# A change to a kernel

A Trainium2 kernel in raw Bass. Each change is traced through the code before it is run; then its result is given, and at the end why.

## The inputs

From the reference program:

~~~python
D_MODEL = 1024
BATCH = 1
SEQ = 256
DEPTH = 2
N_A = DEPTH // 2
N_B = DEPTH - N_A
GLA_HEADS = 4
GLA_QK = D_MODEL // 2
GLA_V = D_MODEL
GLA_HEAD_K = GLA_QK // GLA_HEADS
GLA_HEAD_V = GLA_V // GLA_HEADS
GATE_RANK = 16
GATE_TAU = 16.0
GLA_CHUNK = 64
GLA_IN = 2 * GLA_QK + 2 * GLA_V + GATE_RANK
SB_HEADS = 16
SB_HEAD_DIM = D_MODEL // SB_HEADS
BLOCK_Q = 128
D_FF = 4 * D_MODEL
DEEPNORM_ALPHA = (2.0 * DEPTH) ** 0.25
DEEPNORM_BETA = (8.0 * DEPTH) ** -0.25
LN_EPS = 1e-5
RMS_EPS = 1e-6
HEAD_DIM = 64
N_FOX_HEADS = D_MODEL // (2 * HEAD_DIM)
N_RET_HEADS = D_MODEL // (2 * HEAD_DIM)
FOX_WIDTH = N_FOX_HEADS * HEAD_DIM
RET_WIDTH = N_RET_HEADS * HEAD_DIM
MIX_WIDTH = FOX_WIDTH + RET_WIDTH
D_FF_2 = -(-8 * D_MODEL // (3 * 128)) * 128
CONV_WIDTH = 3
PLE_DIM = 256
Q_BLOCK = 128
RET_CHUNK = 128
ROPE_BASE = 10000.0
NORM_EPS = 1e-6
GN_EPS = 1e-5
IN_SIZES = (FOX_WIDTH, FOX_WIDTH, FOX_WIDTH, N_FOX_HEADS, RET_WIDTH, RET_WIDTH, RET_WIDTH, RET_WIDTH)
def setup_inputs(seed=0):
    out = dict(first_inputs(seed))
    for name, value in second_inputs(seed + 1).items():
        if name != "x":
            out[name + "_2"] = value
    return out
def setup_inputs(seed=0):
    import zlib
    import numpy as np
    out = dict(_drawn_inputs(seed))
    spreads = {}
    factors = {'gla_b_a': 4.48,
     'gla_norm_g': 8.0,
     'forget_bias_2': 25.52,
     'conv_b_2': 8.0,
     'ple_norm_w_2': 5.037}
    for name, (base, spread) in spreads.items():
        noise = np.random.default_rng([zlib.crc32(name.encode()), seed]).standard_normal(out[name].shape)
        drawn = base * np.exp(spread * noise) if base else spread * noise
        out[name] = __import__('jax').numpy.asarray(drawn.astype(out[name].dtype))
    for name, factor in factors.items():
        out[name] = (out[name] * factor).astype(out[name].dtype)
    return out
~~~

## The kernel

This version passes the check below. Parts that the changes do not touch are left out, as marked.

~~~python
import concourse.bass as bass
from concourse import mybir
from contextlib import ExitStack
import numpy as np
S = 256
D = 1024
NT = D // 128
FF = 4096
FF2 = 2816
DEPTH = 2
CW = 2048
N_UP = FF // 256
# ... lines 13 to 17 left out
GLA_H, SB_H, FOX_H, RET_H = 4, 16, 8, 8
# ... lines 19 to 27 left out
C_IN = [C_B2 + PER_B2 * n for n in range(DEPTH)]
# ... lines 29 to 33 left out
RAW, SPLIT = 6, 3
# ... lines 35 to 38 left out
PV = dict(ln_g=0, ln_b=32, b_a=64, gla_g=68, attn_w=70, ffn_w=86, ple_w=102, fin_w=118, conv_w=126,
          conv_b=126 + 6 * FT)
NPV = 126 + 8 * FT
CONST = dict(ident=0, ones=128, blk=384, tri=512, neg=640, scan=768, mask=1024, cos=1408, sin=1664, eps=1920, fold=1922)
NCONST = 1930
def build_program(nc, xT, xtok, lnp, wstream, wa1, wa2, wf, fbias, pT, params, consts, decay, out):
# ... lines 45 to 47 left out
    with ctx:
        def sb(name, shape, dt=f32):
            return ctx.enter_context(nc.sbuf_tensor(name, shape, dt))
        def sem(name):
            return ctx.enter_context(nc.semaphore(name))
        raw = sb("raw", [128, RAW, CW])
        whi = sb("whi", [128, SPLIT, CW], f32r)
        wlo = sb("wlo", [128, SPLIT, CW], f32r)
        hT = sb("hT", [128, NT, S])
        xs = sb("xs", [128, NT, 2, S], f32r)
        xhi, xlo = xs[:, :, 0, :], xs[:, :, 1, :]
# ... lines 59 to 68 left out
        pv = sb("pv", [128, NPV])
# ... lines 70 to 82 left out
        def par(name, i):
            return pv[:, PV[name] + i:PV[name] + i + 1]
# ... lines 85 to 95 left out
        yf, sqf, qf, kf, gf, hf = (flat(t) for t in (y, sq, qT, kT, gT, hT))
        wa2_sb = sqf[:, 1536:2048]
        rs = misc[:, 2048:3072]
        rs1 = misc[:, 2048:2304]
        dec = misc[:, 0:2048].rearrange("p (h s) -> p h s", h=RET_H)
        def wide(ap, n):
            return ap.unsqueeze(1).to_broadcast([ap.shape[0], n, ap.shape[1]])
        def pair(t, j):
            return t[:, 2 * j:2 * j + 2, :]
        def two(ap):
            return ap.rearrange("p (t s) -> p t s", t=2)
        acc = ctx.enter_context(nc.psum_tensor("acc", [128, NT, S], f32))
        ring = ctx.enter_context(nc.psum_tensor("ring", [128, 4, 512], f32))
        def bank(i):
            return ring[:, i, :]
        def acc_bank(i):
            return acc[:, 2 * i:2 * i + 2, :].rearrange("p t s -> p (t s)")
        def in_bank(j):
            return j if j < 4 else j % 2
        raw_in = [sem(f"raw_in{i}") for i in range(RAW)]
        hi_made, lo_made = sem("hi_made"), sem("lo_made")
        chunk_used = sem("chunk_used")
        gemm_free = sem("gemm_free")
        v_half = sem("v_half")
        const_in, wa1_in, par_in, dec_in, p_in = (sem(n) for n in ("const_in", "wa1_in", "par_in", "dec_in", "p_in"))
        x_in = [sem(f"x_in{q}") for q in range(4)]
        half_in, half_hi, half_lo = sem("half_in"), sem("half_hi"), sem("half_lo")
        zeros_made = sem("zeros_made")
        piece_in = [sem(f"piece_in{q}") for q in range(3)] + [raw_in[0]]
        piece_hi, piece_lo = sem("piece_hi"), sem("piece_lo")
        out_made, out_in = sem("out_made"), sem("out_in")
        acc_zero, acc_done, out_done = sem("acc_zero"), sem("acc_done"), sem("out_done")
        xh_made, x_made, h_made = sem("xh_made"), sem("x_made"), sem("h_made")
        y_made, mean_done, yc_made = sem("y_made"), sem("mean_done"), sem("yc_made")
        sq_made, var_done, rs_made = (sem(n) for n in ("sq_made", "var_done", "rs_made"))
        hid_cross, hid_sq, hid_hi, hid_lo = (sem(n) for n in ("hid_cross", "hid_sq", "hid_hi", "hid_lo"))
        a_cross, a_sum, g_cross, g_sum = (sem(n) for n in ("a_cross", "a_sum", "g_cross", "g_sum"))
        a_copied, conv_step, conv_made, gelu_made = (sem(n) for n in ("a_copied", "conv_step", "conv_made", "gelu_made"))
        prod_made, prod_hi, prod_lo = sem("prod_made"), sem("prod_hi"), sem("prod_lo")
        p_hi, p_lo, sig_made = sem("p_hi"), sem("p_lo"), sem("sig_made")
        wf_made, r_col_done, r_col_copied = sem("wf_made"), sem("r_col_done"), sem("r_col_copied")
        silu_made, sq_summed = sem("silu_made"), sem("sq_summed")
        z_scaled, gelu_scaled = sem("z_scaled"), sem("gelu_scaled")
# ... lines 139 to 145 stand in the diff
             "a1_done", "a1_copied", "gate_done", "ln", "cum", "exp", "kend", "dec", "attd", "attc", "attm",
             "ktd", "ktc", "ud", "st", "od", "sq", "var", "rs"))
        signs_made = sem("signs_made")
        s_z, s_abs, s_ln, s_sp, s_hi, s_L, s_lw, s_w, s_wm, s_o = (sem("sb_" + n) for n in ("z", "abs", "ln", "sp", "hi", "L", "lw", "w", "wm", "o"))
        wf_in = sem("wf_in")
        f_part, f_copied = sem("fox_part"), sem("fox_copied")
        f_log, f_logit, f_ln, f_cum, f_z, f_mx, f_e, f_p, f_td, f_tc, f_o = (
            sem("fox_" + n) for n in ("log", "logit", "lnf", "cum", "z", "mx", "e", "p", "td", "tc", "o"))
        r_swap, r_rdy, r_s, r_m, r_o, r_vs, r_vc, r_sq, r_var, r_rs = (
            sem("ret_" + n) for n in ("swap", "rdy", "s", "m", "o", "vs", "vc", "sq", "var", "rs"))
        def tok(t, half):
            return slice(t * D + half * 512, t * D + half * 512 + 512)
        def ln_bank(n, t, half):
            return acc_bank(2 * t + half) if n % 2 else bank(2 * t + half)
        def turn_bank(n, t, half):
# ... lines 161 to 168 stand in the diff
            return slice(q * 512, q * 512 + 512)
        def half(i):
            return slice(i * 1024, i * 1024 + 1024)
        def gains(n):
            return kf if n == 2 else sqf
        def sb_bank(h):
            return acc_bank(2 + h % 2) if h // 2 % 2 else bank(2 + h % 2)
        class Own:
            def __init__(self, eng, s):
                self.eng, self.s, self.n = eng, s, 0
            def mark(self, ins):
                self.n += 1
                ins.then_inc(self.s, 1)
# ... lines 182 to 188 left out
        def _(sp):
# ... lines 190 to 195 left out
            with sp.Fori(1, N_CHUNKS // RAW) as m:
                for j in range(RAW):
                    sp.wait_ge(lo_made, m * RAW + (j + 1 - RAW))
                    sp.dma_start(raw[:, j, :], wstream[m * RAW + j]).then_inc(raw_in[j], 16)
            for c in range(N_CHUNKS // RAW * RAW, N_CHUNKS):
                sp.wait_ge(lo_made, c + 1 - RAW)
# ... lines 202 to 210 left out
        def split_hi(act, c, m=0, per=RAW):
# ... lines 212 to 214 left out
            if c >= SPLIT:
                act.wait_ge(chunk_used, m * per + (c - SPLIT + 1))
            act.copy(whi[:, c % SPLIT, :], raw[:, c % RAW, :]).then_inc(hi_made, 1)
        def split_lo(dve, c, m=0, per=RAW):
            if c >= N_CHUNKS:
                return
            dve.wait_ge(hi_made, m * per + (c + 1))
            if c >= SPLIT:
                dve.wait_ge(chunk_used, m * per + (c - SPLIT + 1))
            dve.tensor_tensor(wlo[:, c % SPLIT, :], raw[:, c % RAW, :], whi[:, c % SPLIT, :].bitcast(f32),
                              ALU.subtract).then_inc(lo_made, 1)
        @block.tensor
        def _(pe):
            def three(o, l1, l2, r1, r2, start, stop, **kw):
# ... lines 229 to 243 stand in the diff
                            mm = three(outs[t], wh[:, w], wl[:, w], xhi[:, k, :], xlo[:, k, :], k == 0 and t == 0,
                                       k == NT - 1, skip_group_check=True)
                    mm.then_inc(chunk_used, 1)
                    return
                for t in range(2):
                    if t and between is not None:
                        between()
                    for k in range(NT):
                        w = slice(k * 256 + t * 128, k * 256 + t * 128 + 128)
                        mm = three(outs[t], wh[:, w], wl[:, w], xhi[:, k, :], xlo[:, k, :], k == 0, k == NT - 1)
                mm.then_inc(chunk_used, 1)
            def rows_wide(c, b, second, ts=(0, 1), X=None, before_second_bank=None):
                wh, wl = whi[:, c % SPLIT, :], wlo[:, c % SPLIT, :]
                pe.wait_ge(lo_made, c + 1)
                for t in ts:
                    at = slice(t * 128, t * 128 + 128)
                    if X is not None:
                        pe.wait_ge(x_made, 4 * X + 2 * t + second + 1)
                    if t and before_second_bank is not None:
                        pe.wait_ge(gemm_free, before_second_bank)
                    for i in range(4):
                        kk, w = 4 * second + i, slice(i * 512, i * 512 + 512)
                        mm = three(bank(b + t), xhi[:, kk, at], xlo[:, kk, at], wh[:, w], wl[:, w], kk == 0, kk == NT - 1,
                                   skip_group_check=True)
                    if second and t == 0:
                        mm.then_inc(v_half, 1)
                if 1 in ts:
                    mm.then_inc(chunk_used, 1)
            def second_gemm():
                for kk in range(NT):
                    if kk % 4 == 0:
                        pe.wait_ge(*((lo_made, 2) if kk else (half_lo, 1)))
# ... lines 276 to 280 left out
            def first_gemm():
# ... lines 282 to 284 left out
                for q in range(4):
                    pe.wait_ge(*((piece_lo, q + 1) if q < 3 else (lo_made, 1)))
                    pe.wait_ge(x_made, q + 1)
# ... lines 288 to 292 left out
                mm.then_inc(chunk_used, 1)
            def wide_gemm(c, b, x_need=None, mc=0, between=None):
                pe.wait_ge(lo_made, mc + (c + 1))
                wh, wl = whi[:, c % SPLIT, :], wlo[:, c % SPLIT, :]
                order = ([(k, t) for k in range(NT) for t in range(2)] if x_need is not None else
                         [(k, t) for t in range(2) for k in range(NT)])
                for k, t in order:
                    if x_need is not None and k % 2 == 0 and t == 0:
                        pe.wait_ge(x_made, 4 * x_need + k // 2 + 1)
# ... lines 302 to 304 left out
                    pe.matmul(bank(b + t)[:, 0:256], wl[:, w], xhi[:, k, :], start=k == 0, stop=False,
                              skip_group_check=True)
                    mm = pe.matmul(bank(b + t), wh[:, w], xs[:, k, :, :].rearrange("p a s -> p (a s)"), start=False,
                                   stop=k == NT - 1, skip_group_check=True)
                mm.then_inc(chunk_used, 1)
            def wide_half(c, X, t):
                at = slice(t * 128, t * 128 + 128)
                if t == 0:
                    pe.wait_ge(lo_made, c + 1)
                wh, wl = whi[:, c % SPLIT, :], wlo[:, c % SPLIT, :]
                for k in range(NT):
                    if k % 4 == 0:
                        pe.wait_ge(x_made, 4 * X + 2 * t + k // 4 + 1)
                    for f in range(2):
                        w, o = slice(k * 256 + f * 128, k * 256 + f * 128 + 128), two(bank(f))
                        pe.matmul(o[:, 0, at], wl[:, w], xhi[:, k, at], start=t == 0 and k == 0, stop=False,
                                  skip_group_check=True)
                        mm = pe.matmul(o[:, :, at], wh[:, w], xs[:, k, :, at], start=False, stop=k == NT - 1,
# ... lines 323 to 328 stand in the diff
                    w = slice(k * D + half * 512, k * D + half * 512 + 512)
                    at = slice(t * 128, t * 128 + 128)
                    pe.matmul(o, l1[:, k, at], wh[:, w], start=first and k == 0, stop=False, skip_group_check=True)
                    pe.matmul(o, l1[:, k, at], wl[:, w], start=False, stop=False, skip_group_check=True)
                    mm = pe.matmul(o, l2[:, k, at], wh[:, w], start=False, stop=last and k == 1, skip_group_check=True)
                return mm
            def busy(o, n):
                for _ in range(n):
                    pe.matmul(o, ident, cosT, start=True, stop=True, skip_group_check=True)
            def turn(n, t, src):
                for half in range(2):
                    pe.wait_ge(ln_h, 4 * n + 2 * t + half + 1)
                    for f in range(4):
                        at = t * D + half * 512 + f * 128
                        mm = pe.transpose(turn_bank(n, t, half)[:, f * 128:f * 128 + 128], src[:, at:at + 128], ident)
                    mm.then_inc(ln_T, 1)
            def last_two(n, a, b, src, early):
                (ca, *xa), (cb, *xb) = a, b
                for half in range(2):
                    rows_half(n, ca, 0, half, *xa, False, False)
                yield
                for half in range(2):
                    rows_half(n, cb, 0, half, *xb, False, True).then_inc(ln_acc, 1)
                for half in range(2):
                    mm = rows_half(n, ca, 1, half, *xa, False, False)
                mm.then_inc(chunk_used, 1)
                rows_half(n, cb, 1, 0, *xb, False, True).then_inc(ln_acc, 1)
# ... lines 356 to 368 stand in the diff
                pe.wait_ge(lo_made, c0 + 3)
                pe.wait_ge(x_made, 4 * X + 3)
                end = last_two(n, (c0 + 2, *x_of(2)), (c0 + 3, *x_of(3)), hf, early)
                next(end)
                pe.wait_ge(lo_made, c0 + 4)
                pe.wait_ge(x_made, 4 * X + 4)
                for _ in end:
                    pass
            def rows_product(n, c0, X, before_second, early):
                for j in range(2):
                    pe.wait_ge(lo_made, c0 + j + 1)
                    pe.wait_ge(x_made, 4 * X + j + 1)
# ... lines 381 to 386 left out
                    mm.then_inc(chunk_used, 1)
                rows_end(n, c0, X, early)
            def down(c, s, mc=0, last=False):
                pe.wait_ge(lo_made, mc + (c + 1))
# ... lines 391 to 398 left out
                mm.then_inc(chunk_used, 1)
# ... lines 400 to 450 left out
            def mlp(n, x_need, last_src, early):
                c0, free, h0, m1 = C_MLP[n], FREE[f"mlp{n}"], N_UP * n, 2 * n + 1
                def hid(i):
                    return hhi[:, i % 3, :, :], hlo[:, i % 3, :, :]
                def step(i, m=0):
                    cu = c0 + 2 * i - 1
                    if i > 1:
                        pe.wait_ge(gemm_free, m * 6 + (free + i - 1))
                    wide_gemm(cu, 2 * (i % 2), mc=m * 12)
                    if i == N_UP - 1:
                        return
                    pe.wait_ge(hid_lo, m * 6 + (h0 + i))
                    pe.wait_ge(lo_made, m * 12 + (cu + 2))
                    for t in range(2):
                        for half in range(2):
                            mm = rows_half(m1, cu + 1, t, half, *hid(i - 1), i == 1, False)
                    mm.then_inc(chunk_used, 1)
                wide_half(c0, x_need, 1)
                for i in range(1, 3):
                    step(i)
                with pe.Fori(0, (N_UP - 4) // 6) as m:
                    for i in range(3, 9):
                        step(i, m)
                step(N_UP - 1)
                pe.wait_ge(hid_lo, h0 + N_UP - 1)
                pe.wait_ge(lo_made, c0 + 2 * N_UP - 1)
                end = last_two(m1, (c0 + 2 * N_UP - 2, *hid(N_UP - 2)), (c0 + 2 * N_UP - 1, *hid(N_UP - 1)), last_src, early)
                next(end)
                pe.wait_ge(hid_lo, h0 + N_UP)
                pe.wait_ge(lo_made, c0 + 2 * N_UP)
                for _ in end:
                    pass
# ... lines 483 to 501 left out
            def score_pair(b0, b1, t, l, r):
# ... lines 503 to 505 left out
                m0 = pe.matmul(b0[:, 256:384], l[even, t, 128:256], r[even, t, 128:256], start=False, stop=False,
                               skip_group_check=True)
                m1 = pe.matmul(b1[:, 256:384], l[odd, t, 128:256], r[odd, t, 128:256], start=False, stop=False,
                               skip_group_check=True)
                return m0, m1
            def value_pair(t, col, W0, W1):
# ... lines 512 to 514 left out
                pe.matmul(o0[:, 128:256], v[:, 1, col:col + 64], W0[:, 256:384], start=False, stop=True,
                          skip_group_check=True)
                return pe.matmul(o1[:, 128:256], v[:, 1, col + 64:col + 128], W1[:, 256:384], start=False, stop=True,
                                 skip_group_check=True)
# ... lines 519 to 535 left out
            def turned_keys():
# ... lines 537 to 542 left out
                for t in range(2):
                    tok = slice(t * 128, t * 128 + 128)
# ... lines 545 to 569 left out
            def output(h):
                for e in range(2):
                    ec = h * 256 + e * 128
                    for t in range(2):
                        pe.matmul(acc[:, 2 * h + e, t * 128:t * 128 + 128], v[:, t, ec:ec + 128],
                                  attm[:, t, h * 128:h * 128 + 128], start=True, stop=False, skip_group_check=True)
                        for n in (2 * t, 2 * t + 1):
                            if n:
                                sc = (n - 1) * 1024 + ec
                                mm = pe.matmul(acc[:, 2 * h + e, n * 64:n * 64 + 64], misc[:, sc:sc + 128],
                                               qT[:, h, n * 64:n * 64 + 64], start=False, stop=True,
                                               skip_group_check=True)
# ... lines 582 to 619 left out
            def sb_sums(h):
                b = sb_bank(h)
                high, low = (sp_part(t, h) for t in (hhi, hlo))
# ... lines 623 to 628 left out
                pe.matmul(b[:, 128:256], neg_r, low[:, 256:384], start=False, stop=True,
                          skip_group_check=True).then_inc(s_lw, 1)
# ... lines 631 to 645 left out
            def out_rows(j, t):
                if t == 0:
                    pe.wait_ge(lo_made, C_SB_O + j + 1)
                    pe.wait_ge(x_made, 4 * 4 + j + 1)
                for half in range(2):
                    mm = rows_half(2, C_SB_O + j, t, half, xhi[:, 2 * j:2 * j + 2, :], xlo[:, 2 * j:2 * j + 2, :], j == 0, False)
                if t:
                    mm.then_inc(chunk_used, 1)
# ... lines 654 to 659 left out
            out_rows(1, 0)
            sb_sums(12)
            sb_sums(13)
            sb_values(5)
            pe.wait_ge(s_w, 14)
            out_rows(0, 1)
            sb_values(6)
            sb_sums(14)
            sb_sums(15)
# ... lines 669 to 675 stand in the diff
                    if L == 0:
                        pe.wait_ge(wf_made, 1)
                    pe.wait_ge(y_made, 4 * 3 * L + 4)
                    by_fours(wf_sb[:, L, :, :]).then_inc(f_part, 1)
                def forget_fold():
                    pe.wait_ge(f_copied, L + 1)
                    pe.matmul(acc[0:FOX_H, 1, :], fold, a1_sb, start=True, stop=True,
                              skip_group_check=True).then_inc(f_log, 1)
                def scale_column():
                    pe.wait_ge(rs_made, 3 * L + 1)
                    for t in range(2):
                        mm = pe.matmul(acc[:, 4, t:t + 1], rs1[:, t * 128:t * 128 + 128], ident[:, 0:1],
                                       start=(t == 0), stop=True, skip_group_check=True)
                    mm.then_inc(r_col_done, 1)
                def fox_scores(p):
# ... lines 691 to 696 left out
                    for part in range(4):
                        for h in (2 * p, 2 * p + 1):
                            b, r = bank(2 + h % 2), slice(64 * (h % 2), 64 * (h % 2) + 40)
                            q, k = qT[head(h), p, :], kT[head(h), p, :]
                            if part == 0:
                                pe.matmul(b[:, 0:128], q[:, 0:128], k[:, 0:128], start=True, stop=False,
                                          skip_group_check=True)
                            elif part == 1:
                                pe.matmul(b[:, 128:384], q[:, 128:256], k, start=False, stop=False,
                                          skip_group_check=True)
                            elif part == 2:
                                pe.matmul(b[:, 0:128], pick[r, h, :], cum_hl[r, 0:128], start=False, stop=False,
                                          skip_group_check=True)
                            else:
                                pe.matmul(b[:, 128:384], pick[r, h, :], cum_hl[r, :], start=False, stop=True,
                                          skip_group_check=True).then_inc(f_z, 1)
                def fox_turn(p):
                    for h in (2 * p, 2 * p + 1):
                        b, P = bank(2 + h % 2), sqf[:, (h % 2) * 384:(h % 2) * 384 + 384]
# ... lines 716 to 718 left out
                        pe.transpose(b[:, 256:384], P[:, 256:384], ident).then_inc(f_td, 1)
                def fox_values(p):
                    if p == 0:
                        pe.wait_ge(gemm_free, FREE[f"in{L}"] + 6)
                    pe.wait_ge(f_tc, FOX_H * L + 2 * p + 2)
                    value_pair(p, p * 128, sqf[:, 768:1152], sqf[:, 1152:1536]).then_inc(f_o, 2)
                for j in range(14):
                    if j >= 4:
                        if j not in (5, 11):
# ... lines 728 to 735 stand in the diff
                        squares_sum(3 * L, acc[:, 7, :])
                        forget_fold()
                    if j == 3:
                        scale_column()
                    if j >= 6 and j % 2 == 0:
                        fox_values((j - 6) // 2)
                    if 4 <= j < 12:
                        (fox_turn if j % 2 else fox_scores)((j - 4) // 2)
                for i in range(RET_H // 2 + 1):
# ... lines 745 to 763 left out
                def variances():
                    for e in range(2):
                        pe.wait_ge(r_sq, 2 * L + e + 1)
                        pe.wait_ge(x_made, 4 * (X + 1) + e + 1)
# ... lines 768 to 783 left out
        def _(act):
# ... lines 785 to 787 left out
            def x_high(X, src, waits):
                for j in range(4):
                    act.wait_ge(*waits(j))
                    act.copy(pair(xhi, j), src(j)).then_inc(xh_made, 1)
# ... lines 792 to 801 left out
            def power(r, psum, scale, eps):
                own.sync(act.activation(r, psum, ACT.Ln, bias=eps_col[eps], scale=scale))
                return act.activation(r, r, ACT.Exp, scale=-0.5)
            def inverse_root(n, psum, eps):
                act.wait_ge(var_done, n + 1)
                power(rs1, psum, 1 / D, eps).then_inc(rs_made, 1)
            def layer_norm(n, X, last=False):
                def scale(t):
                    act.wait_ge(ln_mean, 2 * n + t + 1)
                    st = ln_st[:, t, :]
                    own.sync(act.activation(gf[:, 0:1024], yf[:, t * D:t * D + D], ACT.Square, bias=st[:, 2:3],
# ... lines 813 to 835 stand in the diff
            def load_gb(n):
                act.dma_start(gains(n), lnp[n]).then_inc(gb_in, 16)
            def weighted_high(n, w, i0, j):
                act.wait_ge(y_made, 4 * n + j + 1)
                for t in (2 * j, 2 * j + 1):
                    ins = act.activation(xhi[:, t, :], hT[:, t, :], ACT.Copy, scale=par(w, i0 + t))
                ins.then_inc(xh_made, 1)
            def squares_of_h(n, last=False):
                squares(n, hT, y_made, 4 * n, last)
            def evacuate(c, n, dest, between, first_row, rows_done):
                for j in range(n):
                    split_hi(act, c + j + AHEAD)
                    row = j - first_row
                    if row in (1, 3):
                        b = j % 4 - 1
                        act.wait_ge(v_half, rows_done + row // 2 + 1)
                        act.copy(v_rows(0, row // 2), bank(b)).then_inc(gemm_free, 1)
                        act.wait_ge(chunk_used, c + j + 1)
                        act.copy(v_rows(1, row // 2), bank(b + 1)).then_inc(gemm_free, 1)
                    elif row not in (0, 2):
                        act.wait_ge(chunk_used, c + j + 1)
                        d, func, scale = dest(j)
                        act.activation(d, two(bank(j % 4)), func, scale=scale).then_inc(gemm_free, 1)
# ... lines 859 to 865 left out
            def mlp(n):
                c0, free, h0 = C_MLP[n], FREE[f"mlp{n}"], N_UP * n
                def crossed(c, i, m=0):
                    act.wait_ge(chunk_used, m * 12 + (c + 1))
                    act.copy(pair(qT, i % 3), cross_half(2 * (i % 2))).then_inc(hid_cross, 1)
                def high(i, m=0):
                    s = i % 3
                    act.wait_ge(hid_sq, m * 6 + (h0 + i + 1))
                    act.copy(hhi[:, s, :, :], pair(qT, s)).then_inc(hid_hi, 1)
                def step(i, m=0):
                    cu = c0 + 2 * i - 1
                    split_hi(act, cu + AHEAD, m, 12)
                    crossed(cu, i, m)
                    high(i, m)
                    split_hi(act, cu + 1 + AHEAD, m, 12)
                split_hi(act, c0 + AHEAD)
                crossed(c0, 0)
                high(0)
                for i in range(1, 3):
                    step(i)
                with act.Fori(0, (N_UP - 4) // 6) as m:
                    for i in range(3, 9):
                        step(i, m)
                step(N_UP - 1)
            def ffn(L):
# ... lines 891 to 902 left out
                def high(i, m=0):
                    s = i % 2
                    act.wait_ge(prod_made, m * 2 + (b + i + 1))
                    act.copy(hhi[:, s, :, :], two(gf[:, s * 512:s * 512 + 512])).then_inc(prod_hi, 1)
# ... lines 907 to 1169 left out
        def _(dve):
            own = Own(dve, dve_own)
            def x_low(X, src, js=range(4)):
                for j in js:
                    dve.wait_ge(xh_made, 4 * X + j + 1)
                    dve.tensor_tensor(pair(xlo, j), src(j), pair(xhi, j).bitcast(f32), ALU.subtract).then_inc(x_made, 1)
# ... lines 1176 to 1178 left out
            def layer_norm(n, X, last=False):
                dest = yf if last else hf
                def residual(t, half):
                    if t and half:
                        dve.wait_ge(chunk_used, (C_GLA_O + 4, C_MLP[0] + 2 * N_UP, C_SB_O + 4, C_MLP[1] + 2 * N_UP)[n])
                    else:
                        dve.wait_ge(ln_acc, 3 * n + 2 * t + half + 1)
                    return own.mark(dve.scalar_tensor_tensor(yf[:, tok(t, half)], hf[:, tok(t, half)], ALPHA,
                                                             ln_bank(n, t, half), ALU.mult, ALU.add,
                                                             accum_out=ln_st[:, t, half:half + 1]))
                def centre(t):
                    st = ln_st[:, t, :]
                    dve.tensor_scalar(st[:, 2:3], st[:, 0:1], st[:, 1:2], -1 / D, ALU.add, ALU.mult).then_inc(ln_mean, 1)
                    dve.wait_ge(ln_mean, 2 * n + t + 1)
                    return [own.mark(dve.scalar_tensor_tensor(hf[:, tok(t, half)], yf[:, tok(t, half)], st[:, 2:3],
                                                              gains(n)[:, half * 512:half * 512 + 512], ALU.add, ALU.mult))
                            for half in range(2)]
                def normed(t, half, centred):
                    own.need(centred)
                    if half == 0:
                        dve.wait_ge(ln_rs, 2 * n + t + 1)
# ... lines 1200 to 1215 stand in the diff
                dve.wait_ge(gb_in, 16 * (n + 1))
                residual(0, 0)
                own.need(residual(0, 1))
                c = centre(0)
# ... lines 1220 to 1243 stand in the diff
                    for t in (2 * j, 2 * j + 1):
                        ins = dve.scalar_tensor_tensor(xlo[:, t, :], hT[:, t, :], par(w, i0 + t),
                                                       xhi[:, t, :].bitcast(f32), ALU.mult, ALU.subtract)
                    ins.then_inc(x_made, 1)
            def sum_squares(n):
                dve.wait_ge(sq_made, 4 * n + 4)
                own.sync(dve.tensor_tensor(sq[:, 0:4, :], sq[:, 0:4, :], sq[:, 4:8, :], ALU.add))
                own.sync(dve.tensor_tensor(sq[:, 0:2, :], sq[:, 0:2, :], sq[:, 2:4, :], ALU.add))
                dve.tensor_tensor(sq[:, 0, :], sq[:, 0, :], sq[:, 1, :], ALU.add).then_inc(sq_summed, 1)
            def final_norm():
                for t in range(NT):
                    dve.wait_ge(y_made, 4 * 6 + t // 2 + 1)
                    n = own.mark(dve.tensor_scalar(kT[:, t, :], hT[:, t, :], par("fin_w", t), None, ALU.mult))
                own.need(n)
                dve.wait_ge(rs_made, 6 + 1)
                for j in range(4):
                    dve.tensor_tensor(pair(y, j), pair(kT, j), wide(rs1, 2), ALU.mult).then_inc(out_made, 1)
            def mlp(n):
                c0, free, h0 = C_MLP[n], FREE[f"mlp{n}"], N_UP * n
                def hidden(i, m=0):
                    s = i % 3
                    dve.wait_ge(hid_cross, m * 6 + (h0 + i + 1))
                    dve.tensor_tensor(pair(kT, s), main_half(2 * (i % 2)), pair(qT, s), ALU.add).then_inc(gemm_free, 1)
                    dve.wait_ge(gemm_free, m * 6 + (free + i + 1))
                    dve.scalar_tensor_tensor(pair(qT, s), pair(kT, s), 0.0, pair(kT, s), ALU.max,
                                             ALU.mult).then_inc(hid_sq, 1)
                    dve.wait_ge(hid_sq, m * 6 + (h0 + i + 1))
                    dve.wait_ge(hid_hi, m * 6 + (h0 + i + 1))
                    dve.tensor_tensor(hlo[:, s, :, :], pair(qT, s), hhi[:, s, :, :].bitcast(f32),
                                      ALU.subtract).then_inc(hid_lo, 1)
                def step(i, m=0):
                    cu = c0 + 2 * i - 1
                    split_lo(dve, cu + AHEAD, m, 12)
                    hidden(i, m)
                    split_lo(dve, cu + 1 + AHEAD, m, 12)
                split_lo(dve, c0 + AHEAD)
                hidden(0)
                for i in range(1, 3):
                    step(i)
                with dve.Fori(0, (N_UP - 4) // 6) as m:
                    for i in range(3, 9):
                        step(i, m)
                step(N_UP - 1)
# ... lines 1287 to 1296 left out
            def ffn(L):
# ... lines 1298 to 1300 left out
                def a_part(c, i, m=0):
                    s = i % 2
                    at, half = yf[:, 1024:1536], yf[:, 0:512]
# ... lines 1304 to 1308 left out
                def conv(i, m=0):
                    s = i % 2
                    dve.wait_ge(a_copied, m * 2 + (b + i + 1))
                    for step in range(3):
                        for t in range(2):
                            o = kf[:, s * 512 + t * 256:s * 512 + t * 256 + 256]
                            at = s * 516 + t * 258 + 2 - step
                            tile = m * 4 + (2 * i + t)
                            w = pv[:, bass.ds(tile + (PV["conv_w"] + (3 * L + 2 - step) * FT), 1)]
                            if step == 0:
                                bias = pv[:, bass.ds(tile + (PV["conv_b"] + L * FT), 1)]
                                ins = dve.tensor_scalar(o, qf[:, at:at + 256], w, bias, ALU.mult, ALU.add)
                            else:
                                ins = dve.scalar_tensor_tensor(o, qf[:, at:at + 256], w, o, ALU.mult, ALU.add)
# ... lines 1323 to 1339 left out
                def low(i, m=0):
                    s = i % 2
                    dve.wait_ge(prod_made, m * 2 + (b + i + 1))
                    dve.wait_ge(prod_hi, m * 2 + (b + i + 1))
                    dve.tensor_tensor(hlo[:, s, :, :], two(gf[:, s * 512:s * 512 + 512]), hhi[:, s, :, :].bitcast(f32),
                                      ALU.subtract).then_inc(prod_lo, 1)
# ... lines 1346 to 1386 left out
            for h in range(GLA_H):
                s = slice(h * 256, h * 256 + 256)
                last = dve.tensor_tensor_scan(b4[:, s], scanm, yf[:, s], 0.0, ALU.mult, ALU.add)
# ... lines 1390 to 1406 left out
            for L in range(DEPTH):
                w = pv[:, PV["attn_w"] + 8 * L:PV["attn_w"] + 8 * L + 8].unsqueeze(2).to_broadcast([128, NT, 32])
                ins = dve.tensor_tensor(wf_sb[:, L, :, :], wf_sb[:, L, :, :], w, ALU.mult)
# ... lines 1410 to 1412 left out
            for n in range(3):
                dve.wait_ge(g_ud, max(n + 1, 2))
                for h in range(GLA_H):
                    u = acc_bank(2 * (n % 2) + h // 2)[:, (h % 2) * 256:(h % 2) * 256 + 256]
                    at = n * 1024 + h * 256
                    if n == 0:
                        ins = dve.tensor_copy(misc[:, at:at + 256], u)
                    else:
                        d = sqf[:, h * 256 + n * 64 + 63:h * 256 + n * 64 + 64]
                        ins = dve.scalar_tensor_tensor(misc[:, at:at + 256], misc[:, at - 1024:at - 768], d, u,
# ... lines 1423 to 1429 left out
            for h in range(GLA_H):
                dve.wait_ge(g_rs, h + 1)
                own.sync(dve.tensor_tensor(pair(y, h), pair(acc, h), wide(rs[:, h * 256:h * 256 + 256], 2), ALU.mult))
                for e in range(2):
                    t = 2 * h + e
                    ins = dve.scalar_tensor_tensor(y[:, t, :], y[:, t, :], par("gla_g", e), gT[:, t, :],
# ... lines 1436 to 1497 left out
            layer_norm(3, 6, last=True)
# ... lines 1499 to 1501 left out
            for L in range(DEPTH):
                X = 6 + 4 * L
                sum_squares(3 * L)
                split_lo(dve, C_IN[L] + AHEAD)
                dve.wait_ge(f_part, L + 1)
                dve.tensor_copy(a1_sb, acc[:, 0, :]).then_inc(f_copied, 1)
                split_lo(dve, C_IN[L] + 1 + AHEAD)
                dve.wait_ge(rs_made, 3 * L + 1)
                dve.wait_ge(f_log, L + 1)
                dve.tensor_tensor(cum[:, 1, :], acc[0:FOX_H, 1, :], rs1[0:FOX_H, :], ALU.mult).then_inc(f_logit, 1)
                def scaled(j, dest, scale=1.0):
# ... lines 1513 to 1519 stand in the diff
                own.sync(dve.tensor_scalar(cum[:, 1, :], cum[:, 1, :], fb_sb[:, L:L + 1], 0.0, ALU.add, ALU.min))
                own.sync(dve.tensor_tensor(cum[:, 1, :], cum[:, 1, :], cum[:, 0, :], ALU.subtract))
                own.sync(dve.tensor_tensor_scan(cum[:, 2, :], cst[0:FOX_H, CONST["ones"]:CONST["ones"] + S], cum[:, 1, :],
                                                0.0, ALU.mult, ALU.add))
                dve.wait_ge(pick_made, L + 1)
                for a in (0, 64):
                    n = own.mark(dve.tensor_scalar(cum_hl[a:a + FOX_H, :], cum[:, 2, :], -1.0, None, ALU.mult))
                own.need(n)
                for a in (0, 64):
                    ins = dve.scalar_tensor_tensor(cum_hl[a + 32:a + 32 + FOX_H, :], cum[:, 2, :], -1.0,
                                                   cum_hl[0:FOX_H, :].bitcast(f32), ALU.mult, ALU.subtract)
                ins.then_inc(f_cum, 1)
                scaled(1, pair(qT, 1), 0.125)
                for j in (2, 3):
                    split_lo(dve, C_IN[L] + j + AHEAD)
                    scaled(j, pair(kT, j - 2))
                split_lo(dve, C_IN[L] + 4 + AHEAD)
                def centre_values():
# ... lines 1538 to 1541 left out
                    for t in range(2):
                        ins = dve.scalar_tensor_tensor(by_head[:, t], v_sum[:, t, :].unsqueeze(2).to_broadcast([128, RET_H, 64]),
                                                       -1 / 64, by_head[:, t], ALU.mult, ALU.add)
                    ins.then_inc(r_vc, 1)
                def rotary(n):
                    t, turned = (kT if n else qT)[:, 4:8, :], gT[:, 0:4, :]
# ... lines 1548 to 1550 left out
                    dve.tensor_tensor(t, t, turned, ALU.add).then_inc(r_rdy, 1)
# ... lines 1552 to 1696 left out
    def mlp(n):
        up, down = _cols(i["mlp_w_up"][n]), _rows(i["mlp_w_down"][n])
        parts.append(up[0:1])
        for s in range(1, N_UP):
            parts.extend([up[s:s + 1], down[s - 1:s]])
        parts.append(down[N_UP - 1:])
# ... lines 1703 to 1710 left out
        parts.extend((_wide_cols if p is fv or p is rv else _cols)(p) for p in (fq, fk, fv, rq, rk, rv, rg))
# ... lines 1712 to 1774 left out
~~~

## The check

Each version is built for the chip and then run in the instruction-level simulator with its race detector on. The run must end, and the outputs must be finite and agree with the reference within bounds. A version can fail by a data race, a semaphore race, a deadlock, NaN or inf, wrong values, a read of memory that it has not written, or a refusal by the build. The simulator fills memory that was never written with NaN and refuses most reads of bytes that still belong to an earlier tile.

## Change 1, to the kernel above

~~~diff
--- before.py
+++ after.py
@@ -139,7 +139,7 @@
         pick_made = sem("pick_made")
         proj_done = sem("proj_done")
         xt_in, gb_in = sem("xt_in"), sem("gb_in")
-        ln_acc, ln_mean, ln_rs, ln_h, ln_T, ln_w = (sem("ln_" + n) for n in ("acc", "mean", "rs", "h", "T", "w"))
+        ln_acc, ln_mean, ln_rs, ln_h, ln_T = (sem("ln_" + n) for n in ("acc", "mean", "rs", "h", "T"))
         dve_own, act_own, pool_own = sem("dve_own"), sem("act_own"), sem("pool_own")
         (a1_done, a1_copied, gate_done, g_ln, g_cum, g_exp, g_kend, g_dec, g_attd, g_attc, g_attm, g_ktd, g_ktc,
          g_ud, g_st, g_od, g_sq, g_var, g_rs) = (sem("gla_" + n) for n in (
@@ -161,8 +161,6 @@
             return bank(2 * t + half) if n % 2 else acc_bank(2 * t + half)
         def four(ap):
             return ap.rearrange("p (f s) -> p f s", f=4)
-        def h_weighted(t, half):
-            return four(kf[:, tok(t, half)])
         def x_part(x, t, half):
             return x[:, 4 * half:4 * half + 4, t * 128:t * 128 + 128]
         def piece(q):
@@ -229,15 +227,13 @@
                 pe.matmul(o, l1, r1, start=start, stop=False, **kw)
                 pe.matmul(o, l1, r2, start=False, stop=False, **kw)
                 return pe.matmul(o, l2, r1, start=False, stop=stop, **kw)
-            def gemm(c, b, x_need=None, m=0, turned=False, between=None):
+            def gemm(c, b, x_need=None, m=0, between=None):
                 pe.wait_ge(lo_made, m * RAW + (c + 1))
                 wh, wl = whi[:, c % SPLIT, :], wlo[:, c % SPLIT, :]
                 outs = [bank(b)[:, t * 256:t * 256 + 256] for t in range(2)]
                 if x_need is not None:
                     for k in range(NT):
-                        if turned and k % 4 == 0:
-                            pe.wait_ge(x_made, 4 * x_need + k // 2 + 2)
-                        if not turned and k % 2 == 0:
+                        if k % 2 == 0:
                             pe.wait_ge(x_made, 4 * x_need + k // 2 + 1)
                         for t in range(2):
                             w = slice(k * 256 + t * 128, k * 256 + t * 128 + 128)
@@ -323,6 +319,20 @@
                                        skip_group_check=True)
                 if t == 1:
                     mm.then_inc(chunk_used, 1)
+            def gemm_half(c, X, t):
+                at = slice(t * 128, t * 128 + 128)
+                if t == 0:
+                    pe.wait_ge(lo_made, c + 1)
+                wh, wl = whi[:, c % SPLIT, :], wlo[:, c % SPLIT, :]
+                for k in range(NT):
+                    if k % 4 == 0:
+                        pe.wait_ge(x_made, 4 * X + 2 * t + k // 4 + 1)
+                    for f in range(2):
+                        w = slice(k * 256 + f * 128, k * 256 + f * 128 + 128)
+                        mm = three(two(acc_bank(1))[:, f, at], wh[:, w], wl[:, w], xhi[:, k, at], xlo[:, k, at],
+                                   t == 0 and k == 0 and f == 0, k == NT - 1, skip_group_check=True)
+                if t == 1:
+                    mm.then_inc(chunk_used, 1)
             def rows_half(n, c, t, half, l1, l2, first, last, ks=range(2)):
                 o, wh, wl = ln_bank(n, t, half), whi[:, c % SPLIT, :], wlo[:, c % SPLIT, :]
                 for k in range(2):
@@ -356,13 +366,8 @@
                 turn(n, 0, src)
                 rows_half(n, cb, 1, 1, *xb, False, True).then_inc(chunk_used, 1)
                 yield
-                if early is not None:
-                    early()
-                else:
-                    busy(ln_bank(n, 0, 0)[:, 0:256], 7)
+                early()
                 turn(n, 1, src)
-                if early is None:
-                    busy(ln_bank(n, 0, 0)[:, 0:256], 3)
             def rows_end(n, c0, X, early):
                 def x_of(j):
                     return xhi[:, 2 * j:2 * j + 2, :], xlo[:, 2 * j:2 * j + 2, :]
@@ -669,7 +674,7 @@
             out_rows(1, 1)
             sb_values(7)
             rows_end(2, C_SB_O, 4, lambda: wide_half(C_MLP[1], 5, 0))
-            mlp(1, 5, yf, None)
+            mlp(1, 5, yf, lambda: gemm_half(C_IN[0], 6, 0))
             for L in range(DEPTH):
                 X = 6 + 4 * L
                 def forget_logits():
@@ -728,8 +733,10 @@
                             pe.wait_ge(gemm_free, FREE[f"in{L}"] + (j - 3 if j < 6 else j - 1))
                     if j in (4, 5, 10, 11):
                         rows_wide(C_IN[L] + j, 0, j % 2, (0, 1), None, FREE[f"in{L}"] + {4: 2, 10: 10}[j] if j % 2 == 0 else None)
+                    elif L == 0 and j == 0:
+                        gemm_half(C_IN[0], 6, 1)
                     else:
-                        gemm(C_IN[L] + j, in_bank(j), X if j == 0 else None, turned=L == 0)
+                        gemm(C_IN[L] + j, in_bank(j), X if j == 0 else None)
                     if j == 0:
                         forget_logits()
                     if j == 1:
@@ -813,23 +820,30 @@
                                             accum_out=st[:, 3:4]))
                     own.sync(act.activation(st[:, 4:5], st[:, 3:4], ACT.Ln, bias=eps_col[LN_EPS], scale=1 / D))
                     act.activation(st[:, 4:5], st[:, 4:5], ACT.Exp, scale=-0.5).then_inc(ln_rs, 1)
+                def high_weighted(t, half):
+                    act.wait_ge(ln_T, 4 * n + 2 * t + half + 1)
+                    b = four(turn_bank(n, t, half))
+                    for f in range(4):
+                        ins = act.activation(x_part(xhi, t, half)[:, f, :], b[:, f, :], ACT.Copy,
+                                             scale=par("attn_w", 4 * half + f))
+                    ins.then_inc(xh_made, 1)
                 def high(t, half):
-                    act.wait_ge(ln_w if last else ln_T, (0 if last else 4 * n) + 2 * t + half + 1)
-                    b = h_weighted(t, half) if last else four(turn_bank(n, t, half))
-                    act.copy(x_part(xhi, t, half), b).then_inc(xh_made, 1)
+                    act.wait_ge(ln_T, 4 * n + 2 * t + half + 1)
+                    act.copy(x_part(xhi, t, half), four(turn_bank(n, t, half))).then_inc(xh_made, 1)
                 def keep(t, half):
-                    act.wait_ge(ln_T, 4 * n + 2 * t + half + 1)
+                    act.wait_ge(x_made, 4 * X + 2 * t + half + 1)
                     return act.copy(x_part(hT, t, half), four(turn_bank(n, t, half)))
                 scale(0)
                 for half in range(2):
-                    high(0, half)
+                    (high_weighted if last else high)(0, half)
                 scale(1)
                 if last:
-                    act.wait_ge(ln_h, 4 * n + 4)
+                    act.wait_ge(ln_h, 4 * n + 2)
                     keep(0, 0)
                 for half in range(2):
-                    high(1, half)
+                    (high_weighted if last else high)(1, half)
                 if last:
+                    act.wait_ge(ln_h, 4 * n + 4)
                     keep(0, 1)
                     keep(1, 0).then_inc(y_made, 2)
                     keep(1, 1).then_inc(y_made, 2)
@@ -1200,16 +1214,18 @@
                     dve.scalar_tensor_tensor(dest[:, tok(t, half)], hf[:, tok(t, half)], ln_st[:, t, 4:5],
                                              gains(n)[:, D + half * 512:D + half * 512 + 512], ALU.mult,
                                              ALU.add).then_inc(ln_h, 1)
-                def weighted(t, half):
-                    w = pv[:, PV["attn_w"] + 4 * half:PV["attn_w"] + 4 * half + 4]
-                    dve.wait_ge(ln_T, 4 * n + 2 * t + half + 1)
-                    dve.tensor_tensor(h_weighted(t, half), four(turn_bank(n, t, half)),
-                                      w.unsqueeze(2).to_broadcast([128, 4, 128]), ALU.mult).then_inc(ln_w, 1)
-                def low(t, halves=range(2)):
-                    for half in halves:
+                def low_weighted(t):
+                    for half in range(2):
                         dve.wait_ge(xh_made, 4 * X + 2 * t + half + 1)
-                        dve.tensor_tensor(x_part(xlo, t, half),
-                                          h_weighted(t, half) if last else four(turn_bank(n, t, half)),
+                        b = four(turn_bank(n, t, half))
+                        for f in range(4):
+                            ins = dve.scalar_tensor_tensor(x_part(xlo, t, half)[:, f, :], b[:, f, :], par("attn_w", 4 * half + f),
+                                                           x_part(xhi, t, half)[:, f, :].bitcast(f32), ALU.mult, ALU.subtract)
+                        ins.then_inc(x_made, 1)
+                def low(t):
+                    for half in range(2):
+                        dve.wait_ge(xh_made, 4 * X + 2 * t + half + 1)
+                        dve.tensor_tensor(x_part(xlo, t, half), four(turn_bank(n, t, half)),
                                           x_part(xhi, t, half).bitcast(f32), ALU.subtract).then_inc(x_made, 1)
                 if n == 0:
                     dve.wait_ge(xt_in, 16)
@@ -1220,24 +1236,12 @@
                 normed(0, 0, c[0])
                 normed(0, 1, c[1])
                 residual(1, 0)
-                if last:
-                    weighted(0, 0)
-                    weighted(0, 1)
-                else:
-                    low(0)
+                (low_weighted if last else low)(0)
                 own.need(residual(1, 1))
                 c = centre(1)
                 normed(1, 0, c[0])
                 normed(1, 1, c[1])
-                if not last:
-                    low(1)
-                    return
-                weighted(1, 0)
-                low(0, [0])
-                weighted(1, 1)
-                low(1, [0])
-                low(0, [1])
-                low(1, [1])
+                (low_weighted if last else low)(1)
             def weighted_low(X, w, i0, js=range(4)):
                 for j in js:
                     dve.wait_ge(xh_made, 4 * X + j + 1)
@@ -1513,7 +1517,7 @@
                     dve.wait_ge(chunk_used, C_IN[L] + j + 1)
                     if j in (6, 12):
                         dve.wait_ge(gemm_free, FREE[f"in{L}"] + j)
-                    dve.scalar_tensor_tensor(dest, two(bank(in_bank(j))), scale, wide(rs1, 2), ALU.mult,
+                    dve.scalar_tensor_tensor(dest, two(acc_bank(1) if L + j == 0 else bank(in_bank(j))), scale, wide(rs1, 2), ALU.mult,
                                              ALU.mult).then_inc(gemm_free, 1)
                 scaled(0, pair(qT, 0), 0.125)
                 dve.wait_ge(f_ln, L + 1)
~~~

### Trace

1. The hunks in diff order:
 - The semaphore `ln_w` goes.
 - `h_weighted` (a view of `kf`) goes.
 - `gemm` loses `turned`.
 - `gemm_half(c, X, t)` is added. It accumulates into `acc_bank(1)` and waits on `lo_made` and `x_made`.
 - `last_two` always calls `early()`, and the `busy` fillers go.
 - `mlp(1, 5, yf, ...)` gets `gemm_half(C_IN[0], 6, 0)` as its early work.
 - L=0, j=0 runs `gemm_half(C_IN[0], 6, 1)`.
 - ACT gets `high_weighted`. `keep` now waits on `x_made`, and the `ln_h` waits are split into 4n+2 and 4n+4.
 - DVE gets `low_weighted` in place of `weighted`/`low`.
 - `scaled(0)` at L=0 reads `acc_bank(1)`.

2. Banks at n=3. `ln_bank(3,t,half)` is `acc_bank(2t+half)` and `turn_bank(3,t,half)` is ring `bank(2t+half)`. `gemm_half` therefore writes the bank that held the sum for t=0, half=1. Does its first matmul overtake `residual(0, 1)`, which reads that bank? It first waits `x_made` >= 4*6+0+0+1 = 25. DVE posts 25 in `low_weighted(0)`, after `own.need(residual(0, 1))`. The read is finished by then. `residual(1,0)` and `residual(1,1)` read acc banks 2 and 3, which are different banks.

3. Accumulation bits. `start` is true only at t=0, k=0, f=0, on the first of `three`'s matmuls. The Trainium skill (PSUM page) states that such a matmul clears the written-bits of the whole 2 KiB bank on the quadrants written, and that later matmuls without the flag overwrite where the bit is clear. All outputs span 128 partitions. For f=1 (columns 256:384) and for t=1 (columns 128:256 and 384:512) the first write meets clear bits, overwrites, and then accumulates. Is there a second start in acc bank 1 between the halves? Between them PE runs `turn(3,1,src)`, which writes ring banks 2 and 3. None is found.

4. Thresholds. `low_weighted(0)` posts 25 and 26; `low_weighted(1)` posts 27 and 28. `gemm_half` t=0 waits 25 at k=0 and 26 at k=4; t=1 waits 27 and 28. `x_part(x,t,half)` covers tiles 4*half to 4*half+3 and tokens of block t, which is exactly what k 0..3 and 4..7 read through `at`. While PE reads tokens 0:128 of `xs`, ACT and DVE write tokens 128:256, so the bytes are disjoint. The older reads of `xs` by `wide_gemm` precede the transposes that post `ln_T`, on the same in-order PE.

5. Can PE, ACT and DVE wait in a circle?
 - PE's early call needs x_made 26. That needs xh_made 26 (ACT `high_weighted(0,*)`, from ln_T 13 and 14, issued before early) and DVE reaching `low_weighted(0)`.
 - Before that point DVE waits only for `ln_acc` 3n+3, posted before `turn(n, 0, src)`.
 - ACT then does `scale(1)`, which needs `centre(1)`. That follows `residual(1, 1)`, which waits `chunk_used` C_MLP[1]+32, incremented before the `yield` that precedes early.
 - `keep(0,0)` needs x_made 25 and ln_h 14, both already posted.
 - `high_weighted(1,*)` needs ln_T 15 and 16, from `turn(n,1)` after early. `low_weighted(1)` needs xh_made 27 and 28. `keep(0,1)`, `keep(1,0)` and `keep(1,1)` need 26, 27 and 28.
 No cycle appears.

6. The early call also waits `lo_made` C_IN[0]+1. Is that chunk split before `layer_norm(3)` on ACT and DVE? The last mlp step, i=15, has cu = c0+29 and splits up to c0+30+AHEAD. The mlp stream is 32 chunks, so C_IN[0] is c0+32 if the stages adjoin. AHEAD >= 2 covers it, needing chunk_used c0+30, which arrives earlier. The value of AHEAD and the lines around the norm call are left out. Three split slots fit a lookahead of two, and nothing printed contradicts it; this remains a residual doubt.

7. `keep` and the aliasing of `hT`. `hf` is `hT` flattened, so `keep(0,0)` (tiles 0..3, tokens 0:128) writes within flat 0..1023, the token-block-0 half of `hf`. `normed(0,0)` and `normed(0,1)` must have read it: ln_h 4n+2 = 14 says exactly that. `keep(0,1)` writes flat 1024..2047, which is block 1, and comes after ln_h 16. `keep(1,0)` and `keep(1,1)` follow. The weakened wait is enough.

8. Bank collisions in the ring. ACT reads bank 0, posts xh_made 25, then DVE reads it and posts x_made 25, and only then does `keep(0,0)` read it again. The same chain holds for banks 1 to 3 with 26, 27 and 28. The old explicit `ln_T` wait in `keep` is implied, since ACT itself waited for it in `high_weighted`. Does PE overwrite ring bank 1 for j=1 before `keep(0,1)` is done? `forget_logits()` at j=0 waits `y_made` >= 4, posted by `keep(1,0)` and `keep(1,1)`, which come after all keeps.

9. Reading of the new bank by `scaled(0)`: it waits `chunk_used` C_IN[0]+1, incremented by the last matmul of the t=1 half. `two(acc_bank(1))[:, f, :]` matches weight slice `k*256 + f*128`, the same order as `outs[t]`. Meanwhile PE uses acc[:,0] and acc[:,1] (bank 0), acc[:,4] (bank 2) and acc[:,7] (bank 3), none in bank 1. `fox_values` waits for gemm_free +6 and `f_tc`, beyond `scaled(0)`. The semaphore counts for `gemm_free` are unchanged.

10. Operands. ACT Copy with a [128,1] scale into an f32r tile is the form `weighted_high` uses. `low_weighted` computes b*w - xhi with one PSUM and one SBUF tensor, and the skill's limit is one PSUM tensor input. The weight index 4*half+f equals the tile index, at L=0's offset. Only the fourth instruction of each group posts, on an in-order engine. ACT's read of `pv` follows `ln_T`, which chains back to DVE's earlier uses of `pv`.

11. Leftovers. Does any remaining caller pass `early` as None or give `turned`? `mlp(0)` and `rows_product` are called on left-out lines. mlp begins with `wide_half(c0, x_need, 1)`, so the norm before each mlp must carry the t=0 half as early work. For the norm after mlp(0), `rows_wide` has `ts` and `X` for the same use. `chunk_used` is posted once per chunk, at t=1 only.

12. Forecast: the riskiest access is the early write of `acc_bank(1)`, closed by x_made 25 after `residual(0, 1)`. What remains is the unseen lookahead for chunk C_IN[0]. A pass is expected.

Verdict before the run: it passes the check (chance of passing: 84 in 100).

### Result

The version passed the check.

## Why change 1 passed

A near version failed with a data race:

~~~text
RaceCondition: Single-core race (core 0)
WRITE(hT) without proper synchronization with prior op WRITE(hT) which is DVE instruction #373, but this WRITE is only synchronized with DVE instructions through #372.
Prior Instruction I-8701 : DVE TensorScalarPtr wait:S[ln_mean]>=8 out=[dt.float32@hT_set+1024:[[2048, 128], [1, 512]]] in=[dt.float32@y_set+1024:[[2048, 128], [1, 512]], dt.float32@ln_st_set+7:[[10, 128], [1, 1]], dt.float32@sq_set:[[2048, 128], [1, 512]]] op0=AluOpType.add reverse0=False op1=AluOpType.mult reverse1=False apply_transpose=False is_tensor_scalar_addr=False is_scalar_tensor_tensor=True is_tensor_tensor_scan=False negate_second_output=False  update:S[dve_own]++1
[cut]
~~~

From that version to this one:

~~~diff
--- before.py
+++ after.py
@@ -841,8 +841,9 @@
                     act.wait_ge(ln_h, 4 * n + 2)
                     keep(0, 0)
-                    keep(0, 1)
                 for half in range(2):
                     (high_weighted if last else high)(1, half)
                 if last:
+                    act.wait_ge(ln_h, 4 * n + 4)
+                    keep(0, 1)
                     keep(1, 0).then_inc(y_made, 2)
                     keep(1, 1).then_inc(y_made, 2)
~~~

The easiest place to break is `keep` in the last norm. `hf` is `hT` flattened, so `x_part(hT, 0, 1)`, tiles 4 to 7 with tokens 0:128, falls in flat columns 1024 to 2047. Those columns also hold token block 1 of `hf`, which `centre(1)` writes and `normed(1, half)` reads.

`keep(0, 1)` is therefore a token-block-0 copy that lands on block 1's storage. Two things order it now, and the run does not separate them: its place after `high_weighted(1, 1)`, which waits `ln_T` 16, posted by PE only after PE has waited `ln_h` 16, and the added line `act.wait_ge(ln_h, 4 * n + 4)`, 16 at n = 3. The fourth increment comes from `normed(1, 1)`, after `own.need(centred)` and after both block-1 reads. `keep(0, 0)` touches columns 0 to 1023 only, so 4n+2 = 14 is enough for it.

The near version ran `keep(0, 1)` after 14 only. Its message names the earlier write: a DVE instruction waiting `ln_mean` >= 8, output `hT_set+1024`, 512 columns, which is `centre(1)` at half 0. The later write is not named; it is likely `keep(0, 1)`, the only line moved between the versions. It was ordered with DVE through #372, one short of #373. The rule, that two writes of the same bytes by different engines need synchronization between them, comes from the message; the overlap comes from the code.

On a chip. No chip run of this version is shown, and a pass in the simulator leaves that open.

The trace in hindsight. The forecast was right. Step 7 decided it: it placed `keep(0,1)` on flat 1024..2047, "block 1", after `ln_h` 16. It did not name `centre(1)`'s write, the access the near run caught.

Step 5 is false in "DVE waits only for `ln_acc` 3n+3": on the way to `low_weighted(0)` DVE also waits for `gb_in` 64, `ln_acc` 10 and 11, `ln_mean` 7 and `ln_rs` 7. None of these needs the early work, so its finding stands.

Step 6 rested on left-out lines (`AHEAD`, and `C_B2`, from which `C_IN` is computed), as did step 11 on other callers and step 10 on the arrival of `pv`. The passing run settles these doubts for the simulator.

To carry over. When a copy back into a buffer is moved earlier and that buffer is also used under a flattened layout, work out each copy's flat columns and check that its wait covers the last write and read there in the other layout.
